# A change to a kernel

A Trainium2 kernel in raw Bass. Each change is traced through the code before it is run; then its result is given, and at the end why.

## The inputs

From the reference program:

~~~python
D_MODEL = 1024
BATCH = 1
SEQ = 256
DEPTH = 2
CHUNK = 64
N_MIXERS = 3
ALPHA = (2.0 * DEPTH) ** 0.25
BETA = (8.0 * DEPTH) ** -0.25
LN_EPS = 1e-5
RMS_EPS = 1e-6
SC_WIDTH = 3
MLA_HEADS = 8
QK_NOPE = 128
QK_ROPE = 64
V_HEAD = 128
Q_LORA = 3 * D_MODEL // 8
KV_LORA = D_MODEL // 4
ROPE_THETA = 10000.0
Q_BLOCK = 128
CONF_WIDTH = 31
D_FF = 4 * D_MODEL
N_A = len(range(0, DEPTH, N_MIXERS))
N_B = len(range(1, DEPTH, N_MIXERS))
N_C = len(range(2, DEPTH, N_MIXERS))
DEPTH_2 = 1
LEFT_CHUNKS = 8
BAND = LEFT_CHUNKS + 1
EPS = 1e-5
D_FF_2 = 2816
SSD_HEADS = 16
SSD_HEAD_DIM = 64
SSD_INNER = SSD_HEADS * SSD_HEAD_DIM
SSD_GROUPS = 2
SSD_STATE = 128
CONV_WIDTH = 4
CONV_DIM = SSD_INNER + 2 * SSD_GROUPS * SSD_STATE
ATT_HEADS = 8
ATT_HEAD_DIM = 64
ATT_INNER = ATT_HEADS * ATT_HEAD_DIM
MAX_REL = 256
MIX_WIDTH = SSD_INNER + ATT_INNER
PROJ_DIM = SSD_INNER + CONV_DIM + SSD_HEADS + 3 * ATT_INNER
_drawn_inputs = setup_inputs
def setup_inputs(seed=0):
    out = dict(first_inputs(seed))
    for name, value in second_inputs(seed + 1).items():
        if name != "x":
            out[name + "_2"] = value
    return out
def setup_inputs(seed=0):
    import zlib
    import numpy as np
    out = dict(_drawn_inputs(seed))
    spreads = {}
    factors = {'mla_g_q': 8.0,
     'mla_g_kv': 8.0,
     'ffn1_norm_2': 5.394,
     'mix_norm_2': 2.936,
     'conv_b_2': 15.315,
     'ssd_norm_2': 27.529,
     'rel_bias_2': 26.563,
     'ffn2_norm_2': 23.028,
     'final_norm_2': 22.773,
     'd_skip_2': 46.108}
    for name, (base, spread) in spreads.items():
        noise = np.random.default_rng([zlib.crc32(name.encode()), seed]).standard_normal(out[name].shape)
        drawn = base * np.exp(spread * noise) if base else spread * noise
        out[name] = __import__('jax').numpy.asarray(drawn.astype(out[name].dtype))
    for name, factor in factors.items():
        out[name] = (out[name] * factor).astype(out[name].dtype)
    return out
~~~

## The kernel

This version passes the check below. Parts that the changes do not touch are left out, as marked.

~~~python
from contextlib import ExitStack
import numpy as np
import concourse.bass as bass
from concourse import mybir
F32 = mybir.dt.float32
F32R = mybir.dt.float32r
BF16 = mybir.dt.bfloat16
ACT = mybir.ActivationFunctionType
ALU = mybir.AluOpType
AX_X = mybir.AxisListType.X
P = 128
TOKENS = 256
TILES = TOKENS // P
D = 1024
KD = D // P
HALF = 512
CHUNK_F = 256
CT = CHUNK_F // P
RING = 4
# ... lines 20 to 26 left out
D_FF = 4096
D_FF_2 = 2816
HEADS = 8
NOPE, ROPE, Q_LORA, KV_LORA = 128, 64, 384, 256
# ... lines 31 to 47 left out
ROWS = ROW_XBC_B + XT
C_ID, C_TRI, C_AFTER, C_SWAP, C_COS, C_SIN = 0, 128, 256, 384, 512, 768
C_ALL = 1024
def shape_constants():
# ... lines 52 to 57 left out
    for d in range(P):
        src, sign = (d + h, -1.0) if d % ROPE < h else (d - h, 1.0)
# ... lines 60 to 65 left out
def two_blocks(nc, t, consts, out):
    FF_CHUNKS = D_FF // CHUNK_F
    SG_CHUNKS = D_FF_2 // CHUNK_F
    SC_CHUNKS = D // CHUNK_F
    N_SC = 4 * SC_CHUNKS
    N_FF = 2 * FF_CHUNKS
    N_MLA = 4 + 4 + 2 + 4
    N_SG = 3 * SG_CHUNKS
    MLP_PASSES, GLU_PASSES = (FF_CHUNKS - 4) // 2, (SG_CHUNKS - 3) // 4
    N_HY = 2 + 1 + 6 + 4 + 4 + 6
    S_SC = 0
    DOWN = [S_SC + n for n in (9, 13, 14, 15)]
    S_FF = [S_SC + N_SC, S_SC + N_SC + N_FF + N_MLA]
    S_MLA = S_FF[0] + N_FF
    S_SG = [S_FF[1] + N_FF, S_FF[1] + N_FF + N_SG + N_HY]
    S_HY = S_SG[0] + N_SG
# ... lines 82 to 86 left out
    DQ, KV, UQ, UK, UV, WO = S_MLA, S_MLA + 2, S_MLA + 4, S_MLA + 8, S_MLA + 9, S_MLA + 10
# ... lines 88 to 95 left out
    HV, HX, HQK, HZ, HWO = S_HY, S_HY + 3, S_HY + 9, S_HY + 13, S_HY + 17
# ... lines 97 to 104 left out
    with ExitStack() as ctx:
# ... lines 106 to 112 left out
        x_tok = sb("x_tok", [P, TILES, D])
        normed = sb("normed", [P, TILES, D])
        x_parts = sb("x_parts", [P, KD, 2, TOKENS], F32R)
        xh, xl = x_parts[:, :, 0, :], x_parts[:, :, 1, :]
        hh = sb("hh", [P, 2 * CT, TOKENS], F32R)
        hl = sb("hl", [P, 2 * CT, TOKENS], F32R)
        tmp_a = sb("tmp_a", [P, HALF])
        tmp_b = sb("tmp_b", [P, HALF])
        tmp_c = sb("tmp_c", [P, HALF])
        tmp_d = sb("tmp_d", [P, HALF])
        gain = sb("gain", [P, D])
        bias = sb("bias", [P, D])
        gain2 = sb("gain2", [P, D])
        cst = sb("cst", [P, C_ALL])
        rows = sb("rows", [ROWS, P])
        cols = sb("cols", [P, ROWS])
        zeros = sb("zeros", [P, HALF], BF16)
# ... lines 130 to 139 left out
        acc = ctx.enter_context(nc.psum_tensor("acc", [P, 4, HALF], F32))
        up_banks = ctx.enter_context(nc.psum_tensor("up", [P, 4, HALF], F32))
        up = [up_banks[:, i, :] for i in range(4)]
        ident = cst[:, C_ID:C_ID + P]
        tri = cst[:, C_TRI:C_TRI + P]
        after = cst[:, C_AFTER:C_AFTER + P]
# ... lines 146 to 148 left out
        at = [0]
# ... lines 150 to 166 left out
        at[0] = 0
# ... lines 168 to 183 left out
        y_tok = normed
        z_gate = (bias, xdt_end)
        def adt_tile(tile):
# ... lines 187 to 192 stand in the diff
        first_landed, first_hi, first_lo = sem("first_landed"), sem("first_hi"), sem("first_lo")
        x_landed = [sem(f"x_landed{i}") for i in range(TILES)]
        landed = [sem(f"landed{i}") for i in range(RING)]
        hi_done, lo_done, slab_used = sem("hi_done"), sem("lo_done"), sem("slab_used")
        act_step, dve_step, pool_step = sem("act_step"), sem("dve_step"), sem("pool_step")
        cols_turned, cols_ready, pool_ready = sem("cols_turned"), sem("cols_ready"), sem("pool_ready")
        class Sems:
            def __init__(self, part, names):
                self.s = {n: sem(f"{part}_{n}") for n in names.split()}
            def __getitem__(self, n):
                return self.s[n]
        NORMS = 8
        norm = [Sems(f"norm{b}", "rows rstd tok" + " stat" * (b <= 4) + " resid squares" * (b >= 4)) if b else None for b in range(NORMS)]
        turned, operand_high, operand_low, acc_part, seeded = (
            sem("turned"), sem("operand_high"), sem("operand_low"), sem("acc_part"), sem("seeded"))
# ... lines 208 to 213 left out
        hy = Sems("hy", "rows tap0 conv xbc dt_abs dt_exp adt qk_out v_out cum_ps cum_out cum_rows cum_kept cum_wide0 cum_wide1 decays "
                        "xs_ps xs_out y_skip xdt hank bias_ready cb_ps cb_act cb seg exp seg_w y_ps off_ps off_taken "
                        "y_sum z_gate y_gated sumsq rstd y_n y_ps_t y_hi y_lo gate")
# ... lines 217 to 232 left out
        def pair(a):
            return a.rearrange("p (f n) -> p f n", f=CT)
# ... lines 235 to 248 left out
        def _(sp):
# ... lines 250 to 274 left out
            def mlp_weights(i):
                w1, w2 = up_chunks(t["ff_w1"][i]), down_chunks(t["ff_w2"][i])
                first = up_view(t["ff_w1"][i])
# ... lines 278 to 283 left out
                with sp.Fori(0, MLP_PASSES) as it:
                    for j in range(4):
                        sp.wait_ge(lo_done, 4 * it + (s + 3 + j - RING + 1))
                        chunk = 2 * it + (0, 3, 1, 4)[j]
# ... lines 288 to 382 left out
        def _(pool):
# ... lines 384 to 482 left out
        def _(act):
# ... lines 484 to 488 left out
            def copy(dst, src, **kw):
                return nc.scalar.activation(dst, src, ACT.Copy, **kw)
            def round_slab(m):
                if m >= N_SLABS:
                    return
                act.wait_ge(landed[m % RING], landed_at[m])
                if m >= RING:
                    act.wait_ge(slab_used, m - RING + 1)
                copy(weight_hi[:, m % RING, 0:width[m]], raw[:, m % RING, 0:width[m]]).then_inc(hi_done, 1)
            def round_slab_at(m, off):
# ... lines 499 to 515 stand in the diff
                copy(acc[:, n, :], x_tok[:, tile, h * HALF:(h + 1) * HALF], scale=factor).then_inc(seeded, 1)
# ... lines 517 to 524 stand in the diff
                    else:
                        act.wait_ge(slab_used, last + 1)
# ... lines 527 to 537 stand in the diff
                    nc.scalar.activation(normed[:, tile, c], x_tok[:, tile, c], ACT.Square, scale=float(D) ** -0.5,
                                         accum_out=mean_sq[:, tile, h:h + 1]).then_inc(norm[b]["squares"], 1)
            operand_hi(0)
            act.wait_ge(first_landed, 16)
            copy(columns(weight_hi, 0), columns(raw, 0)).then_inc(first_hi, 1)
            act.wait_ge(landed[0], landed_at[0])
            copy(columns(weight_hi, 1), columns(raw, 1)).then_inc(hi_done, 1)
# ... lines 545 to 583 left out
            def first_chunks(n, s, k, func, src_ready, factor):
# ... lines 585 to 595 left out
                for tile in range(TILES):
                    act.wait_ge(fresh["turned"], TILES * n + tile + 1)
# ... lines 598 to 601 left out
                round_slab(s + 5)
            def mlp_part(i, b):
# ... lines 604 to 611 stand in the diff
                round_slab(s + 6)
                with act.Fori(0, MLP_PASSES) as it:
                    for j in range(4):
                        n = s + 3 + j
                        par = j // 2
# ... lines 617 to 623 stand in the diff
                            small_out(1 - par)
                            round_slab_at(n + RING, 4 * it)
# ... lines 626 to 648 stand in the diff
                round_slab(s + 6)
                act.wait_ge(q["summed"], 2 * before + 1)
                gate()
                def chunk(off, c, j, rounded):
                    n = s + 3 + j
                    act.wait_ge(slab_used, off + (n + 1))
# ... lines 655 to 661 stand in the diff
                    act.wait_ge(slab_used, off + (n + 3))
# ... lines 663 to 666 left out
                def c_par(j):
                    return j // 3 % 2
                with act.Fori(0, GLU_PASSES) as it:
                    for j in range(0, 12, 3):
                        rounded = lambda m: round_slab_at(m, 12 * it)
                        chunk(12 * it, 4 * it + j // 3, j, rounded)
                        next_gate(12 * it, 4 * it + j // 3, j, rounded)
                n = s + N_SG - 6
                act.wait_ge(slab_used, n + 1)
# ... lines 676 to 682 stand in the diff
                act.wait_ge(q["summed"], 2 * (before + SG_CHUNKS - 1) - 1)
# ... lines 684 to 697 stand in the diff
                                     acc[:, 2 * tile, 0:Q_LORA], ACT.Square, scale=float(Q_LORA) ** -0.5,
                                     accum_out=sumsq[:, tile:tile + 1]).then_inc(mla["sumsq"], 1)
            round_slab(DQ + RING)
# ... lines 701 to 736 left out
            def attention(i, scale, maxima, prob, s_tile, t_bank, o_hi, o_tiles, lag):
# ... lines 738 to 756 left out
                def output(h):
                    if h >= lag:
                        g = h - lag
                        act.wait_ge(q["o_ps"], g + 1)
                        dst, src = o_tiles(g)
# ... lines 762 to 764 left out
            for h in range(HEADS + 3):
                output_a(h)
                heads_a(h)
                if h == 1:
                    act.wait_ge(slab_used, UV + 1)
                    copy(v_a[:, 0, :].rearrange("p (h n) -> p h n", h=2), acc[:, 0:2, :]).then_inc(mla["v0"], 1)
                if 2 <= h <= 5:
                    act.wait_ge(mla["v0"], 1)
                    act.wait_ge(mla["v1"], 1)
                    seed(h - 2, (norm[2]["tok"], 2 * TILES), ALPHA)
                if h in (6, 7):
# ... lines 776 to 788 stand in the diff
            round_slab(HV + RING)
            round_slab(HV + 1 + RING)
            act.wait_ge(hy["dt_abs"], 1)
            nc.scalar.activation(dt_work[:, 2, :], dt_work[:, 1, :], ACT.Exp).then_inc(hy["dt_exp"], 1)
            act.wait_ge(hy["rows"], 64)
# ... lines 794 to 815 left out
            def keys_queries(j):
                act.wait_ge(slab_used, HQK + j + 1)
                part = slice(CT * (j % 2), CT * (j % 2) + CT)
                src = up[2 + j % 2][:, :].rearrange("p (f n) -> p f n", f=CT)
# ... lines 820 to 873 left out
            round_slab(HZ + 3 + RING)
            round_slab(HWO + RING)
            for g in range(4):
# ... lines 877 to 888 stand in the diff
            vec = nc.vector
# ... lines 890 to 893 left out
            def rest(dst, whole, high):
                return vec.tensor_tensor(dst, whole, high.bitcast(F32), ALU.subtract)
            def split_slab(m):
                if m >= N_SLABS:
                    return
                dve.wait_ge(hi_done, m + 1)
                w = width[m]
                rest(weight_lo[:, m % RING, 0:w], raw[:, m % RING, 0:w], weight_hi[:, m % RING, 0:w])\
                    .then_inc(lo_done, 1)
# ... lines 903 to 907 left out
            def halves(a):
                return a.rearrange("p (h n) -> p h n", h=2)
            def operand_lo(b, tiles=range(TILES)):
                for tile in tiles:
                    for h in range(2):
                        g = 2 * tile + h
                        dve.wait_ge(operand_high, 4 * b + g + 1)
                        rest(xl[:, 4 * h:4 * h + 4, tile * P:(tile + 1) * P],
                             up[g][:, :].rearrange("p (k n) -> p k n", k=4),
                             xh[:, 4 * h:4 * h + 4, tile * P:(tile + 1) * P]).then_inc(operand_low, 1)
            def product_done(b, tile, h, last):
                if tile == 0:
                    dve.wait_ge(acc_part, 2 * (b - 1) + 1)
                elif h == 0:
                    dve.wait_ge(acc_part, 2 * (b - 1) + 2)
# ... lines 923 to 939 stand in the diff
                        ins = vec.scalar_tensor_tensor(x[:, c], acc[:, 2 * tile + h, :], mean_var[:, tile, 0:1], gain[:, c],
                                                       ALU.subtract, ALU.mult)
                    then(ins)
                    dve.wait_ge(norm[b]["rstd"], roots[tile])
# ... lines 944 to 949 stand in the diff
                    x = x_tok[:, tile, HALVES[h]]
                    product_done(b, tile, h, last)
                    vec.scalar_tensor_tensor(x, acc[:, n, :], factor, x, ALU.mult, ALU.add)\
                        .then_inc(norm[b]["resid"], 1)
            def rms_norm(b, row, roots, rows_landed, tiles=range(TILES), of_acc=False):
                for tile in tiles:
                    dve.wait_ge(norm[b]["rstd"], roots[tile])
                    dve.wait_ge(norm[b]["rows"], rows_landed)
                    if b == 5:
                        dve.wait_ge(norm[b]["resid"], 2 * tile + 2)
                    for h, c in enumerate(HALVES):
                        src = acc[:, 2 * tile + h, :] if of_acc else x_tok[:, tile, c]
                        vec.scalar_tensor_tensor(normed[:, tile, c], src, rstd[:, 2 + tile:3 + tile],
                                                 row[:, c], ALU.mult, ALU.mult).then_inc(norm[b]["tok"], 1)
            operand_lo(0)
            dve.wait_ge(first_hi, 1)
            rest(columns(weight_lo, 0), columns(raw, 0), columns(weight_hi, 0)).then_inc(first_lo, 1)
            dve.wait_ge(hi_done, 1)
            rest(columns(weight_lo, 1), columns(raw, 1), columns(weight_hi, 1)).then_inc(lo_done, 1)
# ... lines 969 to 1002 left out
            layer_norm(1, S_SC + N_SC - 1, 32, "tok")
# ... lines 1004 to 1009 stand in the diff
                    dve.wait_ge(fresh["act"], TILES * n + tile + 1)
                    a = (tmp_a, tmp_b)[tile][:, 0:k * P]
                    b = acc[:, tile, k * P:2 * k * P] if both else a
                    vec.tensor_tensor((tmp_c, tmp_d)[tile][:, 0:k * P], a, b, ALU.mult).then_inc(fresh["hidden"], 1)
# ... lines 1014 to 1019 left out
            def mlp_part(i):
                s, q, before = S_FF[i], mlp, i * (FF_CHUNKS - 2)
                def squared(c, par):
                    vec.tensor_tensor(pair(tmp_b[:, :]), main_part(2 * par), pair(tmp_a[:, :]), ALU.add)\
                        .then_inc(q["summed"], 1)
                    dve.wait_ge(q["summed"], c)
                    vec.scalar_tensor_tensor(tmp_c[:, :], tmp_b[:, :], 0.0, tmp_b[:, :], ALU.max, ALU.mult)\
                        .then_inc(q["squared"], 1)
                first_chunks(i, s, 4, False, q["chunk"])
                dve.wait_ge(q["small_out"], before + 1)
                squared(before + 1, 0)
                split_slab(s + 6)
                with dve.Fori(0, MLP_PASSES) as it:
                    for j in range(4):
                        n = s + 3 + j
                        par = j // 2
                        if j % 2 == 0:
                            dve.wait_ge(q["hidden_hi"], 2 * it + (before + 1 + par))
                            hidden_lo(par, tmp_c).then_inc(q["chunk"], 1)
                        else:
                            dve.wait_ge(q["small_out"], 2 * it + (before + 2 + par))
                            squared(2 * it + (before + 2 + par), 1 - par)
                        split_slab_at(n + RING, 4 * it)
                n = s + N_FF - 5
                dve.wait_ge(q["hidden_hi"], before + FF_CHUNKS - 3)
                hidden_lo(0, tmp_c).then_inc(q["chunk"], 1)
# ... lines 1046 to 1055 stand in the diff
                    dve.wait_ge(q["small_out"], n)
                    vec.tensor_tensor(pair(t[:, :]), main_part(b), pair(t[:, :]), ALU.add).then_inc(q["summed"], 1)
                def gated(c):
                    dve.wait_ge(q["gate"], c)
                    dve.wait_ge(q["summed"], 2 * c)
                    vec.tensor_tensor(tmp_d[:, :], tmp_b[:, :], tmp_c[:, :], ALU.mult).then_inc(q["hidden"], 1)
# ... lines 1062 to 1064 left out
                def chunk(c, j, split):
                    n = s + 3 + j
                    par = (j // 3 + 1) % 2
# ... lines 1068 to 1082 left out
                n, c = s + N_SG - 6, before + SG_CHUNKS - 2
                chunk(SG_CHUNKS - 3, 12 * GLU_PASSES, split_slab)
                summed(2 * c + 1, 0, tmp_a)
# ... lines 1086 to 1097 stand in the diff
            dve.wait_ge(mla["rows"], 32)
            dve.wait_ge(mla["rstd"], 1)
# ... lines 1100 to 1146 left out
            def attention(i, prob, s_bank, row_max, o_part, o_lo, o_hi, lag, late=False):
                q = att[i]
                def step(h, between=None):
# ... lines 1150 to 1161 left out
                    for g in range(max(h - lag - (late and h == HEADS), 0), h - lag + (not late or h != HEADS - 1)):
                        dve.wait_ge(q["o_hi"], g + 1)
                        dst, src = o_part(g)
# ... lines 1165 to 1168 left out
            for h in range(HEADS + 3):
                heads_a(h)
                if h == 1:
                    dve.wait_ge(slab_used, UV + 1)
                    vec.tensor_copy(halves(v_a[:, 1, :]), acc[:, 2:4, :]).then_inc(mla["v1"], 1)
                if h in (7, 8):
                    split_slab((UK, UV)[h - 7] + RING)
            split_slab(WO + RING)
            split_slab(WO + 1 + RING)
# ... lines 1178 to 1190 stand in the diff
            for tile in range(TILES):
                vec.tensor_copy(v_b[:, tile, VDT // 2:], acc[:, 2 * tile + 1, 0:ATT_INNER - VDT // 2])\
# ... lines 1193 to 1195 left out
            x_dt, neg_abs, e_dt, z_dt, z2_dt, series, dt, _, adt, exp_a = [dt_work[:, i, :] for i in range(10)]
            minus_adt = z_dt
            dve.wait_ge(hy["rows"], 64)
# ... lines 1199 to 1316 left out
            split_slab(HWO + RING)
            for g in range(4):
                tile, f = g % 2, g // 2
# ... lines 1320 to 1332 stand in the diff
        def _(pe):
            mm = nc.tensor.matmul
            def weights(m, off=0):
                pe.wait_ge(lo_done, off + (m + 1))
# ... lines 1337 to 1387 left out
            def token_block(dst, s_h, s_l, w_h, w_l, first, last):
                open_group = dict(skip_group_check=True)
                for d, h, l in zip(dst, w_h, w_l):
                    mm(d, s_h, h, start=first, stop=False, **open_group)
                    mm(d, s_h, l, start=False, stop=False, **open_group)
                for d, h in zip(dst, w_h):
                    ins = mm(d, s_l, h, start=False, stop=last, **open_group)
                return ins
# ... lines 1396 to 1402 stand in the diff
                for j in range(k_tiles):
                    if j and between:
                        between()
# ... lines 1406 to 1428 stand in the diff
                for h in range(2):
                    if b:
                        pe.wait_ge(norm[b]["tok"], 2 * tile + h + 1)
                    for j in range(4):
                        f = (4 * h + j) * P
                        ins = nc.tensor.transpose(up[2 * tile + h][:, j * P:(j + 1) * P], src[:, tile, f:f + P], ident)
                    ins.then_inc(turned, 1)
# ... lines 1436 to 1442 left out
            for c in range(SC_CHUNKS):
# ... lines 1444 to 1463 left out
                if c >= 2:
                    weights(m)
                    pe.wait_ge(sc["chunk"], c - 1)
                    pe.wait_ge(seeded, 4)
# ... lines 1468 to 1474 stand in the diff
                def pieces(j, f):
                    at = (f - k_tiles[j][0]) * n * len(dst)
                    return [(d, slice(at + i * n, at + (i + 1) * n)) for i, d in enumerate(dst)]
                for j, ks in enumerate(k_tiles):
                    weights(m + j)
                    for f in ks:
                        if f % 4 == 0:
                            pe.wait_ge(operand_high, 4 * b + 2 * tile + f // 4 + 1)
# ... lines 1483 to 1493 left out
                    if tile:
                        ins.then_inc(slab_used, 1)
# ... lines 1496 to 1502 stand in the diff
                def turn_hidden():
                    for tile in range(TILES):
                        pe.wait_ge(fresh["hidden"], TILES * n + tile + 1)
# ... lines 1506 to 1508 left out
                        ins.then_inc(fresh["turned"], 1)
                weights(s + 2)
                wide_product(s + 2, 0, turn_hidden)
# ... lines 1512 to 1518 stand in the diff
                    for j in range(4):
                        m = s + 3 + j
                        weights(m, 4 * it)
                        if j % 2:
                            wide_product(m, (2, 0)[j // 2])
                        else:
                            pe.wait_ge(q["chunk"], 2 * it + (before + 1 + j // 2))
                            down_product(m, *hidden(j // 2), CT)
                m = s + N_FF - 5
                weights(m)
                pe.wait_ge(q["chunk"], before + FF_CHUNKS - 3)
# ... lines 1530 to 1541 stand in the diff
                    weights(m, off)
                    pe.wait_ge(q["chunk"], c + (before + 2))
                    wide_product(m, 2)
                    weights(m + 1, off)
                    down_product(m + 1, *hidden(par), CT)
                def next_gate(off, c, m):
                    weights(m + 2, off)
                    pe.wait_ge(q["summed"], 2 * c + (sums + 1))
                    wide_product(m + 2, 0)
                with pe.Fori(0, GLU_PASSES) as it:
                    for j in range(4):
                        up_and_down(12 * it, 4 * it + j, s + 3 + 3 * j, j % 2)
                        next_gate(12 * it, 4 * it + j, s + 3 + 3 * j)
                m, c = s + N_SG - 6, SG_CHUNKS - 3
                weights(m)
                pe.wait_ge(q["chunk"], c + (before + 2))
                wide_product(m, 2)
                weights(m + 1)
                pe.wait_ge(q["summed"], 2 * c + (sums + 1))
                wide_product(m + 1, 0)
# ... lines 1562 to 1573 stand in the diff
                        c = k * step
                        cut = slice(tile * P, (tile + 1) * P)
                        ins = token_block([dst(tile)], xh[:, x_tile + k, cut], xl[:, x_tile + k, cut],
# ... lines 1577 to 1598 left out
            for g in range(3):
                pe.wait_ge(mla["latent"], TILES if g < 2 else 2 * TILES)
                blocks = (((0, 0), (0, 1), (1, 0), (1, 1)), ((2, 0), (2, 1)), ((0, 0), (0, 1), (1, 0), (1, 1)))[g]
                src = latent_kv if g == 2 else latent_q
# ... lines 1603 to 1659 left out
            def mla_score(h, tile, dst):
                queries, keys = slice(tile * P, (tile + 1) * P), slice(0, (tile + 1) * P)
                mm(dst, q_nope[:, h, queries], k_nope[:, h, keys], start=True, stop=False, skip_group_check=True)
                mm(dst, q_rot[:, h // 2, queries], k_rot[:, h % 2, keys], start=False, stop=False, skip_group_check=True)
# ... lines 1664 to 1670 stand in the diff
            pe.wait_ge(mla["rotated"], 6)
# ... lines 1672 to 1677 left out
            for k in range(KKV):
                for tile in range(TILES):
                    cut = slice(tile * P, (tile + 1) * P)
# ... lines 1681 to 1695 left out
            for g in range(HEADS + 1):
                if g == 1:
                    step(g, values_ready)
                elif g in (6, 8):
# ... lines 1700 to 1709 stand in the diff
            fresh_product(5, HV, VDT_K, [acc[:, n, 0:VDT // 2] for n in (2, 3)], VDT // 2, 1)
            for j in range(6):
                weights(HX + j)
# ... lines 1713 to 1799 left out
            def first_tile():
                pe.wait_ge(hy["z_gate"], 4 * TILES)
                pe.wait_ge(hy["y_sum"], 2 + 4)
                weights(HWO)
# ... lines 1804 to 1810 stand in the diff
                for n in range(2 * TILES):
# ... lines 1812 to 1819 left out
            weights(HWO + 1)
# ... lines 1821 to 1830 stand in the diff
    "mla_w_uk", "mla_w_uv", "mla_w_o", "ff_w1", "ff_w2", "ln_mix_g", "ln_mix_b", "ln_ff_g", "ln_ff_b",
# ... lines 1832 to 1847 left out
~~~

## The check

Each version is built for the chip and then run in the instruction-level simulator with its race detector on. The run must end, and the outputs must be finite and agree with the reference within bounds. A version can fail by a data race, a semaphore race, a deadlock, NaN or inf, wrong values, a read of memory that it has not written, or a refusal by the build. The simulator fills memory that was never written with NaN and refuses most reads of bytes that still belong to an earlier tile. The race detector takes semaphore waits and drains, with what follows from them, as order. Queue order serves between TensorE's matmuls and transposes, except in the row-tile case below; on another engine it does not order a compute instruction's write after an earlier compute instruction's read, whatever the distance. It also counts as data races, when nothing orders them, two engines on one PSUM bank and 32-partition quadrant, reads included; two matmuls from different row tiles of one tiling mode into one bank and quadrant; and two Pool instructions in which different Q7 cores both read or both write the same 16 partitions, the cores being counted from each operand's start partition. A wait on an engine's compute instruction covers its earlier compute instructions. Most reads of SBUF or PSUM bytes last written under another tensor's name are refused, padding included.

## Change 1, to the kernel above

~~~diff
--- before.py
+++ after.py
@@ -187,6 +187,7 @@
             return dt_work[:, 8, tile * SSD_HEADS:(tile + 1) * SSD_HEADS]
         def cum_head(tile, h):
             return dt_work[:, 4, tile * SSD_HEADS + h:tile * SSD_HEADS + h + 1]
+        end_hi, end_lo = xh[:, 0:2 * CT, P:TOKENS], xl[:, 0:2 * CT, P:TOKENS]
         head_max = sb("head_max", [P, 2, HEADS, 2])
         head_sum = sb("head_sum", [P, 2, HEADS, 2])
         ident_landed, const_landed, out_landed = sem("ident_landed"), sem("const_landed"), sem("out_landed")
@@ -499,17 +500,13 @@
                 act.wait_ge(landed[m % RING], off * (16 // RING) + landed_at[m])
                 act.wait_ge(slab_used, off + (m - RING + 1))
                 copy(weight_hi[:, m % RING, 0:width[m]], raw[:, m % RING, 0:width[m]]).then_inc(hi_done, 1)
-            def operand_hi(b, between=(), first=None):
-                for g in range(4):
-                    tile, h = g // 2, g % 2
-                    act.wait_ge(turned, 4 * b + g + 1)
-                    copy(xh[:, 4 * h:4 * h + 4, tile * P:(tile + 1) * P],
-                         up[g][:, :].rearrange("p (k n) -> p k n", k=4)).then_inc(operand_high, 1)
-                    if g == 1 and first:
-                        first()
-                    if g == 1:
-                        for m in between:
-                            round_slab(m)
+            def operand_hi(b, tiles=range(TILES)):
+                for tile in tiles:
+                    for h in range(2):
+                        g = 2 * tile + h
+                        act.wait_ge(turned, 4 * b + g + 1)
+                        copy(xh[:, 4 * h:4 * h + 4, tile * P:(tile + 1) * P],
+                             up[g][:, :].rearrange("p (k n) -> p k n", k=4)).then_inc(operand_high, 1)
             def seed(n, src_ready, factor):
                 tile, h = n // 2, n % 2
                 act.wait_ge(*src_ready)
@@ -517,8 +514,8 @@
             def keep_residual(n):
                 c = slice((n % 2) * HALF, (n % 2 + 1) * HALF)
                 copy(x_tok[:, n // 2, c], acc[:, n, :], scale=0.5).then_inc(norm[5]["resid"], 1)
-            def acc_squares(b, last, keep):
-                for n in range(2 * TILES):
+            def acc_squares(b, last, parts):
+                for n in parts:
                     tile, h = n // 2, n % 2
                     if n < 3:
                         act.wait_ge(acc_part, 2 * (b - 1) + 1 + tile)
@@ -527,11 +524,8 @@
                     nc.scalar.activation(normed[:, tile, h * HALF:(h + 1) * HALF], acc[:, n, :], ACT.Square,
                                          scale=float(D) ** -0.5, accum_out=mean_sq[:, tile, h:h + 1])\
                         .then_inc(norm[b]["squares"], 1)
-                    if keep and n in (1, 2):
-                        for m in range(2 * n - 2, n + 1):
-                            keep_residual(m)
-            def mean_squares(b):
-                for n in range(2 * TILES):
+            def mean_squares(b, parts):
+                for n in parts:
                     tile, h = n // 2, n % 2
                     c = slice(h * HALF, (h + 1) * HALF)
                     act.wait_ge(norm[b]["resid"], n + 1)
@@ -604,8 +598,10 @@
                 s, q, before = S_FF[i], mlp, i * (FF_CHUNKS - 2)
                 def small_out(par):
                     copy(pair(tmp_a[:, :]), small_part(2 * par)).then_inc(q["small_out"], 1)
-                def hidden_hi(par):
-                    copy(hh[:, CT * par:CT * par + CT, :], pair(tmp_c[:, :])).then_inc(q["hidden_hi"], 1)
+                def hidden_hi(dst):
+                    copy(dst, pair(tmp_c[:, :])).then_inc(q["hidden_hi"], 1)
+                def end_hidden_hi():
+                    copy(end_hi, tmp_c[:, :].rearrange("p (k n) -> p k n", k=2 * CT)).then_inc(q["hidden_hi"], 1)
                 first_chunks(i, s, 4, ACT.Relu, (norm[b]["tok"], 2 * TILES), ALPHA)
                 act.wait_ge(slab_used, s + 3)
                 small_out(0)
@@ -617,7 +613,7 @@
                         if j % 2 == 0:
                             round_slab_at(n + RING, 4 * it)
                             act.wait_ge(q["squared"], 2 * it + (before + 1 + par))
-                            hidden_hi(par)
+                            hidden_hi(hh[:, CT * par:CT * par + CT, :])
                         else:
                             act.wait_ge(slab_used, 4 * it + (n + 1))
                             act.wait_ge(q["summed"], 2 * it + (before + 1 + par))
@@ -626,23 +622,23 @@
                 n = s + N_FF - 5
                 round_slab(n + RING)
                 act.wait_ge(q["squared"], before + FF_CHUNKS - 3)
-                hidden_hi(0)
+                hidden_hi(hh[:, 0:CT, :])
                 act.wait_ge(slab_used, n + 2)
                 act.wait_ge(q["summed"], before + FF_CHUNKS - 3)
                 small_out(1)
+                act.wait_ge(q["squared"], before + FF_CHUNKS - 2)
+                end_hidden_hi()
                 round_slab(n + 1 + RING)
-                act.wait_ge(slab_used, n + 3)
-                act.wait_ge(q["squared"], before + FF_CHUNKS - 2)
-                hidden_hi(1)
-                round_slab(n + 2 + RING)
             def glu_part(i, b):
                 s, q, before = S_SG[i], glu, i * (SG_CHUNKS - 1)
                 def small_out(dst, b):
                     copy(pair(dst[:, :]), small_part(b)).then_inc(q["small_out"], 1)
                 def gate():
                     nc.scalar.activation(tmp_c[:, :], tmp_a[:, :], ACT.Silu).then_inc(q["gate"], 1)
-                def hidden_hi(par):
-                    copy(hh[:, CT * par:CT * par + CT, :], pair(tmp_d[:, :])).then_inc(q["hidden_hi"], 1)
+                def hidden_hi(dst):
+                    copy(dst, pair(tmp_d[:, :])).then_inc(q["hidden_hi"], 1)
+                def end_hidden_hi():
+                    copy(end_hi, tmp_d[:, :].rearrange("p (k n) -> p k n", k=2 * CT)).then_inc(q["hidden_hi"], 1)
                 first_chunks(2 + i, s, CT, ACT.Silu, (norm[b]["resid"], 2 * TILES), 2.0)
                 act.wait_ge(slab_used, s + 3)
                 small_out(tmp_a, 0)
@@ -655,7 +651,8 @@
                     small_out(tmp_b, 2)
                     rounded(n + RING)
                     act.wait_ge(q["hidden"], c + (before + 1))
-                    hidden_hi((c_par(j) + 1) % 2)
+                    par = (c_par(j) + 1) % 2
+                    hidden_hi(hh[:, CT * par:CT * par + CT, :])
                     rounded(n + 1 + RING)
                 def next_gate(off, c, j, rounded):
                     n = s + 3 + j
@@ -676,7 +673,7 @@
                 small_out(tmp_b, 2)
                 round_slab(n + RING)
                 act.wait_ge(q["hidden"], before + SG_CHUNKS - 2)
-                hidden_hi(1)
+                hidden_hi(hh[:, CT:2 * CT, :])
                 act.wait_ge(slab_used, n + 2)
                 small_out(tmp_a, 0)
                 round_slab(n + 1 + RING)
@@ -684,14 +681,18 @@
                 gate()
                 act.wait_ge(slab_used, n + 3)
                 small_out(tmp_b, 2)
+                act.wait_ge(q["hidden"], before + SG_CHUNKS - 1)
+                end_hidden_hi()
                 round_slab(n + 2 + RING)
-                act.wait_ge(q["hidden"], before + SG_CHUNKS - 1)
-                act.wait_ge(slab_used, n + 4)
-                hidden_hi(0)
-                round_slab(n + 3 + RING)
-            operand_hi(1, [S_FF[0] + 2])
+            operand_hi(1, [0])
+            round_slab(S_FF[0] + 2)
+            operand_hi(1, [1])
             mlp_part(0, 1)
-            operand_hi(2, [S_MLA + 2, S_MLA + 3])
+            round_slab(S_MLA + 1)
+            operand_hi(2, [0])
+            round_slab(S_MLA + 2)
+            round_slab(S_MLA + 3)
+            operand_hi(2, [1])
             act.wait_ge(slab_used, DQ + 2)
             for tile in range(TILES):
                 nc.scalar.activation((tmp_a, tmp_b)[tile][:, 0:Q_LORA],
@@ -776,13 +777,28 @@
                     round_slab((UK, UV)[h - 6] + RING)
             round_slab(WO + RING)
             round_slab(WO + 1 + RING)
-            operand_hi(3, [S_FF[1] + 2])
+            operand_hi(3, [0])
+            round_slab(S_FF[1] + 2)
+            operand_hi(3, [1])
             mlp_part(1, 3)
-            mean_squares(4)
-            operand_hi(4, [S_SG[0] + 2])
+            round_slab(S_SG[0] + 1)
+            mean_squares(4, (0, 1))
+            operand_hi(4, [0])
+            round_slab(S_SG[0] + 2)
+            mean_squares(4, (2, 3))
+            operand_hi(4, [1])
             glu_part(0, 4)
-            acc_squares(5, S_HY - 1, True)
-            operand_hi(5, [S_HY + 2, S_HY + 3], lambda: keep_residual(3))
+            acc_squares(5, S_HY - 1, (0, 1))
+            keep_residual(0)
+            keep_residual(1)
+            round_slab(S_HY + 1)
+            operand_hi(5, [0])
+            round_slab(S_HY + 2)
+            for n in (2, 3):
+                acc_squares(5, S_HY - 1, [n])
+                keep_residual(n)
+            round_slab(S_HY + 3)
+            operand_hi(5, [1])
             for tile in range(TILES):
                 act.wait_ge(slab_used, HV + 3)
                 copy(v_b[:, tile, 0:VDT // 2], acc[:, 2 * tile, 0:VDT // 2]).then_inc(hy["v_out"], 1)
@@ -877,12 +893,16 @@
                 act.wait_ge(hy["y_ps_t"], g + 1)
                 copy(xh[:, 4 * (g // 2):4 * (g // 2) + 4, (g % 2) * P:(g % 2 + 1) * P],
                      up[g][:, :].rearrange("p (k n) -> p k n", k=4)).then_inc(hy["y_hi"], 1)
-            for j in (1, 2, 3):
+            for j in (1, 2):
                 round_slab(HWO + j + RING)
-            mean_squares(6)
-            operand_hi(6, [S_SG[1] + 2])
+            mean_squares(6, (0, 1))
+            round_slab(S_SG[1] + 1)
+            operand_hi(6, [0])
+            mean_squares(6, (2, 3))
+            round_slab(S_SG[1] + 2)
+            operand_hi(6, [1])
             glu_part(1, 6)
-            acc_squares(7, S_SG[1] + N_SG - 1, False)
+            acc_squares(7, S_SG[1] + N_SG - 1, range(4))
         @block.vector
         def _(dve):
             steps = [0]
@@ -923,17 +943,19 @@
                 else:
                     dve.wait_ge(slab_used, last + 1)
             HALVES = (slice(0, HALF), slice(HALF, D))
-            def layer_norm(b, last, rows_landed, ready, middle=None, roots=(1, 2)):
+            def layer_norm(b, last, rows_landed, ready, behind_first=None, before_sum=None, behind_sum=None, roots=(1, 2)):
                 for tile in range(TILES):
                     x = x_tok[:, tile, :]
                     for h, c in enumerate(HALVES):
+                        if tile and h and before_sum:
+                            before_sum()
                         product_done(b, tile, h, last)
                         ins = vec.bn_stats(stat[:, tile, h, :], acc[:, 2 * tile + h, :])
                     then(ins)
                     vec.bn_aggr(mean_var[:, tile, :], stat[:, tile, :, :].rearrange("p a b -> p (a b)"))\
                         .then_inc(norm[b]["stat"], 1)
-                    if tile and middle:
-                        middle()
+                    if tile and behind_sum:
+                        behind_sum()
                     dve.wait_ge(norm[b]["rows"], rows_landed)
                     dve.wait_ge(norm[b]["stat"], tile + 1)
                     for h, c in enumerate(HALVES):
@@ -944,6 +966,8 @@
                     for c in HALVES:
                         vec.scalar_tensor_tensor(x[:, c], x[:, c], rstd[:, tile:tile + 1], bias[:, c],
                                                  ALU.mult, ALU.add).then_inc(norm[b][ready], 1)
+                    if tile == 0 and behind_first:
+                        behind_first()
             def add_product(b, last, factor, parts=range(2 * TILES)):
                 for n in parts:
                     tile, h = n // 2, n % 2
@@ -1004,6 +1028,8 @@
             operand_lo(1)
             def hidden_lo(par, whole):
                 return rest(hl[:, CT * par:CT * par + CT, :], pair(whole[:, :]), hh[:, CT * par:CT * par + CT, :])
+            def end_rest(whole):
+                return rest(end_lo, whole[:, :].rearrange("p (k n) -> p k n", k=2 * CT), end_hi)
             def first_chunks(n, s, k, both, ready):
                 split_slab(s + 2)
                 for tile in range(TILES):
@@ -1046,10 +1072,9 @@
                 split_slab(n + RING)
                 dve.wait_ge(q["small_out"], before + FF_CHUNKS - 2)
                 squared(before + FF_CHUNKS - 2, 1)
+                dve.wait_ge(q["hidden_hi"], before + FF_CHUNKS - 2)
+                end_rest(tmp_c).then_inc(q["chunk"], 1)
                 split_slab(n + 1 + RING)
-                dve.wait_ge(q["hidden_hi"], before + FF_CHUNKS - 2)
-                hidden_lo(1, tmp_c).then_inc(q["chunk"], 1)
-                split_slab(n + 2 + RING)
             def glu_part(i):
                 s, q, before = S_SG[i], glu, i * (SG_CHUNKS - 1)
                 def summed(n, b, t):
@@ -1086,12 +1111,11 @@
                 split_slab(n + 1 + RING)
                 summed(2 * c + 2, 2, tmp_b)
                 gated(c + 1)
+                dve.wait_ge(q["hidden_hi"], c + 1)
+                end_rest(tmp_d).then_inc(q["chunk"], 1)
                 split_slab(n + 2 + RING)
-                dve.wait_ge(q["hidden_hi"], c + 1)
-                hidden_lo(0, tmp_d).then_inc(q["chunk"], 1)
-                split_slab(n + 3 + RING)
             mlp_part(0)
-            layer_norm(2, S_MLA - 1, 32, "tok", lambda: operand_lo(2, [0]))
+            layer_norm(2, S_MLA - 1, 32, "tok", lambda: split_slab(S_MLA + 1), behind_sum=lambda: operand_lo(2, [0]))
             operand_lo(2, [1])
             split_slab(S_MLA + 2)
             split_slab(S_MLA + 3)
@@ -1178,13 +1202,17 @@
             layer_norm(3, WO + 3, 32, "tok")
             operand_lo(3)
             mlp_part(1)
-            layer_norm(4, S_SG[0] - 1, 48, "resid", lambda: rms_norm(4, gain2[:, :], (2, 4), 48, [0]), (1, 3))
+            layer_norm(4, S_SG[0] - 1, 48, "resid", lambda: split_slab(S_SG[0] + 1),
+                       lambda: rms_norm(4, gain2[:, :], (2, 4), 48, [0]), roots=(1, 3))
+            operand_lo(4, [0])
             rms_norm(4, gain2[:, :], (2, 4), 48, [1])
-            operand_lo(4)
+            operand_lo(4, [1])
             glu_part(0)
-            rms_norm(5, gain[:, :], (1, 2), 16, of_acc=True)
+            rms_norm(5, gain[:, :], (1, 2), 16, [0], of_acc=True)
+            split_slab(HV + 1)
             operand_lo(5, [0])
             split_slab(HV + 2)
+            rms_norm(5, gain[:, :], (1, 2), 16, [1], of_acc=True)
             split_slab(HV + 3)
             operand_lo(5, [1])
             dve.wait_ge(slab_used, HV + 3)
@@ -1320,13 +1348,15 @@
                 dve.wait_ge(hy["y_hi"], g + 1)
                 rest(xl[:, 4 * f:4 * f + 4, tile * P:(tile + 1) * P], up[g][:, :].rearrange("p (k n) -> p k n", k=4),
                      xh[:, 4 * f:4 * f + 4, tile * P:(tile + 1) * P]).then_inc(hy["y_lo"], 1)
-            for j in (1, 2, 3):
+            for j in (1, 2):
                 split_slab(HWO + j + RING)
-            add_product(6, HWO + 5, 1.0, range(3))
+            add_product(6, HWO + 5, 1.0, (0, 1))
             rms_norm(6, gain[:, :], (1, 2), 16, [0])
-            add_product(6, HWO + 5, 1.0, [3])
+            split_slab(S_SG[1] + 1)
+            add_product(6, HWO + 5, 1.0, (2, 3))
+            operand_lo(6, [0])
             rms_norm(6, gain[:, :], (1, 2), 16, [1])
-            operand_lo(6)
+            operand_lo(6, [1])
             glu_part(1)
             rms_norm(7, gain[:, :], (1, 2), 16, of_acc=True)
         @block.tensor
@@ -1396,7 +1426,7 @@
             def down_block(m, s_h, s_l, j, tile, halves, first, last):
                 cut = slice(tile * P, (tile + 1) * P)
                 c = [slice(j * D + h * HALF, j * D + (h + 1) * HALF) for h in halves]
-                return token_block([acc[:, 2 * tile + h, :] for h in halves], s_h(j)[:, cut], s_l(j)[:, cut],
+                return token_block([acc[:, 2 * tile + h, :] for h in halves], s_h(j, cut), s_l(j, cut),
                                    [weight_hi[:, m % RING, x] for x in c], [weight_lo[:, m % RING, x] for x in c],
                                    first, last)
             def down_product(m, s_h, s_l, k_tiles, between=None):
@@ -1406,23 +1436,28 @@
                     for tile in range(TILES):
                         ins = down_block(m, s_h, s_l, j, tile, (0, 1), False, False)
                 ins.then_inc(slab_used, 1)
-            def last_products(b, k_tiles, slabs):
-                for tile, halves in ((0, (0, 1)), (1, (0,)), (1, (1,))):
-                    for n, (m, s_h, s_l, ready) in enumerate(slabs):
-                        if tile == 0:
-                            weights(m)
-                            ready()
-                        for j in range(k_tiles):
-                            ins = down_block(m, s_h, s_l, j, tile, halves, False, (n, j) == (len(slabs) - 1, k_tiles - 1))
-                        if tile and halves == (1,):
-                            ins.then_inc(slab_used, 1)
-                    if halves != (1,):
-                        ins.then_inc(acc_part, 1)
+            def last_products(b, k_tiles, slabs, before=None, turn=None):
+                def run(tile, n, halves, last):
+                    m, s_h, s_l, _ = slabs[n]
+                    for j in range(k_tiles):
+                        if tile and (n, halves[0], j) == before:
+                            turn()
+                        ins = down_block(m, s_h, s_l, j, tile, halves, False, last and j == k_tiles - 1)
+                    return ins
+                end = len(slabs) - 1
+                for n, (m, _, _, ready) in enumerate(slabs):
+                    weights(m)
+                    ready()
+                    ins = run(0, n, (0, 1), n == end)
+                ins.then_inc(acc_part, 1)
+                for n in range(end):
+                    run(1, n, (0, 1), False).then_inc(slab_used, 1)
+                run(1, end, (0,), True).then_inc(acc_part, 1)
+                run(1, end, (1,), True).then_inc(slab_used, 1)
             def hidden(par, j0=0):
-                return (lambda j: hh[:, CT * par + j0 + j, :]), (lambda j: hl[:, CT * par + j0 + j, :])
-            def keep_warm(n):
-                for _ in range(n):
-                    mm(up[3][:, :], zeros[:, 0:P], zeros[:, :], start=True, stop=True)
+                return (lambda j, cut: hh[:, CT * par + j0 + j, cut]), (lambda j, cut: hl[:, CT * par + j0 + j, cut])
+            def end_hidden():
+                return (lambda j, cut: end_hi[:, TILES * j + cut.start // P, :]), (lambda j, cut: end_lo[:, TILES * j + cut.start // P, :])
             def turn_tile(b, src, tile):
                 if b == 0:
                     pe.wait_ge(x_landed[tile], 16)
@@ -1468,7 +1503,7 @@
                     down_product(m, *hidden(c % 2), CT)
                     m += 1
             last_products(1, CT, [(m + j, *hidden(j), lambda c=SC_CHUNKS - 1 + j: pe.wait_ge(sc["chunk"], c))
-                                  for j in range(2)])
+                                  for j in range(2)], (1, 1, 1), lambda: turn_tile(1, x_tok, 0))
             def fresh_product(b, m, k_tiles, dst, n, tile, middle=lambda: None):
                 open_group = dict(skip_group_check=True)
                 cut = slice(tile * P, (tile + 1) * P)
@@ -1496,7 +1531,6 @@
                 return ins
             BY_FOUR = (range(0, 4), range(4, KD))
             def first_chunks(n, b, src, s, k, ready):
-                turn_tile(b, src, 0)
                 fresh_product(b, s, BY_FOUR, [acc[:, 0, :]], HALF, 0, lambda: turn_tile(b, src, 1))\
                     .then_inc(fresh["sum"], 1)
                 fresh_product(b, s, BY_FOUR, [acc[:, 1, :]], HALF, 1)
@@ -1512,7 +1546,7 @@
                 pe.wait_ge(seeded, 4 * SEEDS[n] + 4)
                 pe.wait_ge(*ready)
             SEEDS = (1, 3, 4, 5)
-            def mlp_part(i, b, src):
+            def mlp_part(i, b, src, at, turn):
                 s, q, before = S_FF[i], mlp, i * FF_CHUNKS
                 first_chunks(i, b - 1, src, s, 4, (q["chunk"], before + 2))
                 with pe.Fori(0, MLP_PASSES) as it:
@@ -1530,12 +1564,9 @@
                 down_product(m, *hidden(0), CT)
                 weights(m + 1)
                 wide_product(m + 1, 2)
-                weights(m + 2)
-                pe.wait_ge(q["chunk"], before + FF_CHUNKS - 2)
-                down_product(m + 2, *hidden(1), CT)
-                last_products(b, CT, [(m + 3, *hidden(0), lambda: pe.wait_ge(q["chunk"], before + FF_CHUNKS - 1)),
-                                      (m + 4, *hidden(1), lambda: pe.wait_ge(q["chunk"], before + FF_CHUNKS))])
-            def glu_part(i, b, src):
+                last_products(b, CT, [(m + 2 + n, *rows, lambda c=before + FF_CHUNKS - 2 + n: pe.wait_ge(q["chunk"], c))
+                                      for n, rows in enumerate((hidden(1), hidden(0), end_hidden()))], at, turn)
+            def glu_part(i, b, src, at=None, turn=None):
                 s, q, before, sums = S_SG[i], glu, i * (SG_CHUNKS + 1), 2 * i * (SG_CHUNKS - 1)
                 first_chunks(2 + i, b - 1, src, s, CT, (q["chunk"], before + 2))
                 def up_and_down(off, c, m, par):
@@ -1562,12 +1593,9 @@
                 weights(m + 2)
                 pe.wait_ge(q["summed"], 2 * c + (sums + 2))
                 wide_product(m + 2, 2)
-                weights(m + 3)
-                down_product(m + 3, *hidden(0), CT)
-                last_products(b, CT, [(m + 4, *hidden(1), lambda: pe.wait_ge(q["chunk"], before + SG_CHUNKS)),
-                                      (m + 5, *hidden(0), lambda: pe.wait_ge(q["chunk"], before + SG_CHUNKS + 1))])
-            mlp_part(0, 2, x_tok)
-            turn_tile(2, x_tok, 0)
+                last_products(b, CT, [(m + 3 + n, *rows, lambda c=before + SG_CHUNKS - 1 + n: pe.wait_ge(q["chunk"], c))
+                                      for n, rows in enumerate((hidden(0), hidden(1), end_hidden()))], at, turn)
+            mlp_part(0, 2, x_tok, (2, 0, 0), lambda: turn_tile(2, x_tok, 0))
             def token_product(m, dst, n, step, k_tiles, x_tile, first, last, tiles=range(TILES)):
                 for tile in tiles:
                     for k in range(k_tiles):
@@ -1664,7 +1692,7 @@
                 return mm(dst[:, tile * P + P - ATTN_CHUNK:tile * P + P], mask_row[:, :], mask_ones[:, :], start=False,
                           stop=True, skip_group_check=True)
             def latent_rows(c):
-                return (lambda j: xh[:, CT * c + j, :]), (lambda j: xl[:, CT * c + j, :])
+                return (lambda j, cut: xh[:, CT * c + j, cut]), (lambda j, cut: xl[:, CT * c + j, cut])
             def heads_out(c):
                 pe.wait_ge(att[0]["o_lo"], CT * c + 2)
             pe.wait_ge(pool_ready, 4)
@@ -1700,10 +1728,11 @@
                     step(g, lambda: first_rows((g - 6) // 2))
                 else:
                     step(g)
-            last_products(3, CT, [(WO + c, *latent_rows(c), lambda c=c: heads_out(c)) for c in (2, 3)])
-            mlp_part(1, 4, x_tok)
-            glu_part(0, 5, normed)
-            turn_tile(5, normed, 0)
+            last_products(3, CT, [(WO + c, *latent_rows(c), lambda c=c: heads_out(c)) for c in (2, 3)],
+                          (1, 1, 1), lambda: turn_tile(3, x_tok, 0))
+            mlp_part(1, 4, x_tok, None, None)
+            turn_tile(4, normed, 0)
+            glu_part(0, 5, normed, (1, 0, 1), lambda: turn_tile(5, normed, 0))
             pe.wait_ge(norm[5]["resid"], TILES)
             fresh_product(5, HV, VDT_K, [acc[:, n, 0:VDT // 2] for n in (0, 1)], VDT // 2, 0, lambda: turn_tile(5, normed, 1))
             pe.wait_ge(norm[5]["resid"], 2 * TILES)
@@ -1804,7 +1833,7 @@
                 pe.wait_ge(att[1]["o_lo"], 4)
                 first_rows_of(0)
             def head_rows(c):
-                return (lambda j: hh[:, CT * c + j, :]), (lambda j: hl[:, CT * c + j, :])
+                return (lambda j, cut: hh[:, CT * c + j, cut]), (lambda j, cut: hl[:, CT * c + j, cut])
             step(HEADS - 1)
             step(HEADS, first_tile)
             def turn_y():
@@ -1821,10 +1850,10 @@
             pe.wait_ge(att[1]["o_lo"], HEADS)
             down_product(HWO + 1, *head_rows(1), CT, between=turn_y)
             pe.wait_ge(hy["y_lo"], 2)
-            for c in range(2):
-                weights(HWO + 2 + c)
-                down_product(HWO + 2 + c, *latent_rows(c), CT)
-            last_products(6, CT, [(HWO + 2 + c, *latent_rows(c), lambda: pe.wait_ge(hy["y_lo"], 4)) for c in (2, 3)])
+            weights(HWO + 2)
+            down_product(HWO + 2, *latent_rows(0), CT)
+            last_products(6, CT, [(HWO + 2 + c, *latent_rows(c), lambda c=c: pe.wait_ge(hy["y_lo"], 4 if c > 1 else 2))
+                                  for c in (1, 2, 3)], (2, 0, 0), lambda: turn_tile(6, normed, 0))
             glu_part(1, 7, normed)
 _NAMES = [
     "x", "sc_w_in", "sc_conv_w", "sc_w_out", "mla_w_dq", "mla_g_q", "mla_w_uq", "mla_w_dkv", "mla_g_kv",
~~~

### Trace

1. Hunks in order.
- New views `end_hi`, `end_lo`: `xh`/`xl` k-tiles 0..3, tokens 128..255.
- ACT: `operand_hi` takes `tiles`; `acc_squares` and `mean_squares` take `parts`. The last hidden chunk of both MLP and GLU goes to `end_hi`. Slab roundings are redistributed around the norms.
- DVE: `layer_norm` gains `behind_first`, `before_sum`, `behind_sum`. `end_rest` writes `end_lo`; splits and norms are interleaved per tile.
- PE: row getters take `cut`. `last_products` is reordered, may hold three slabs, and calls `turn` inside. `keep_warm` is gone. `first_chunks` no longer turns tile 0. Bodies 1, 2, 3, 5 and 6 turn tile 0 inside `last_products`; body 4 turns it afterwards.

2. Layout of the end chunk. `tmp_c` is 2 x 256 per partition, seen as 4 x 128, so k = 2*f + token half. PE reads `end_hi[:, TILES * j + cut.start // P, :]`: j=1, tile 1 gives k=3, which is feature tile 1, tokens 128..255. It matches. The low part uses the same view, and each operand is [P,128] float32r in SBUF. The shapes are legal for ACT, DVE and PE.

3. Does `end_hi` overwrite the block input while a wide product still reads `xh`? MLP: `n = s+27`, and the last wide product is slab n+1. ACT has `act.wait_ge(slab_used, n + 2)` before `end_hidden_hi()`. GLU: the last wide product is n+2 (`wide_product(m + 2, 2)`), and ACT waits `slab_used, n + 3`. DVE writes `end_lo` only after `hidden_hi`, which carries ACT's wait. Closed by those waits.

4. Chunk counts, MLP. `first_chunks` gives 2, six passes give 12, `hidden_lo(0, ...)` makes 15, `end_rest` makes 16. PE waits 14, 15, 16 for slabs n+2, n+3, n+4 with `hidden(1), hidden(0), end_hidden()`. The loop uses chunks 1..12 and slab n uses 13 on `hidden(0)`. Chunk 15 rewrites `hh` half 0, so is slab n done? `round_slab(n + RING)` just before waits `slab_used >= n+1`. Yes. `hidden_hi` totals 12+1+1 = 14 = FF_CHUNKS-2, as awaited.

5. GLU: `first_chunks` 2, passes 8, `chunk(8)` makes 11, end makes 12. PE waits 10, 11, 12 with hidden 0, 1, end. Final ordinary write is `hh[:, CT:2 * CT, :]`, half 1, read by m+4. Its previous reader is c=7 at slab s+25; `round_slab(n + RING)` with n=s+27 waits beyond it. `hidden_hi` reaches 10 per part = `c + 1`. Closed.

6. `last_products`, three slabs a, b, c. Tile 0 runs all three and `acc_part` rises. Tile 1 runs a (slab_used+1), b (slab_used+1), c half 0 (`acc_part`), c half 1 (slab_used+1). Each slab is counted once, in order. Bank acc[2] is complete at the second `acc_part`, acc[3] at the last `slab_used`; `product_done` waits exactly these. DVE reads acc[0], acc[1] while PE writes banks 2 and 3. No bank is shared.

7. Do the early turns deadlock? Body 2, `(2,0,0)`: PE has finished tile 1 of a and b, then waits `norm[2]["tok"]` 1, 2. DVE tile 0 needs `acc_part` 3, rows and rstd. Its splits before that end at n+5, whose rounding waits `slab_used` n+2. ACT then does `round_slab(S_MLA + 1)`, which waits `slab_used` n+3, given by a's tile 1 ahead of the turn. DVE's `behind_first` split follows. `operand_lo(2, [0])` runs in tile 1 after the sums, when PE has passed the turn. No cycle.

8. Body 5, `(1, 0, 1)`: ACT squares 0, 1, keeps 0, 1 (resid 2), and rounds S_HY+1 on slab S_HY-3, used before the turn. DVE `rms_norm(5, ..., [0])` needs rstd 1 and resid 2. Would rstd 1 wait for all four squares? The Pool lines are left out. `roots` (1, 2) is one count per tile, and body 6 formerly normalised tile 0 before part 3 was added, so there Pool cannot need four. For body 5 it remains slightly open.

9. Body 5 continued: ACT rounds S_HY+2 on slab S_HY-2, whose tile 1 part holds the turn; PE has passed it, since ACT already got `turned`. Squares 2 wait `acc_part` 10, squares 3 the last slab. DVE splits HV+2 before `rms_norm` tile 1. PE overwrites acc[0], acc[1] after resid 2 and tok 2, so both ACT and DVE readers are done; acc[2], acc[3] likewise after resid 4, with tile 1 turned on tok 4.

10. Body 4: the sixth positional argument is `before_sum`, so `rms_norm(4, ..., [0])` runs between the two `bn_stats` of tile 1. It needs rstd 2, from squares 2, from resid 2, all tile 0 work. ACT first rounds S_SG[0]+1, which needs only the first tile 1 slab. rstd order 1,2,3,4 fits `roots=(1, 3)` and (2, 4). Its read of `x_tok` follows DVE's own write through the ACT and rstd chain, a real wait. The statistics of half 0 are still covered by `then(ins)` on half 1. `operand_lo(4, [0])` needs `turn_tile(4, normed, 0)`, which needs tok 2 only. ACT's parts 2, 3 then follow resid 3, 4, and `rms_norm` tile 1 follows those. Closes.

11. Body 6: slab HWO+3 now belongs to `last_products`. `round_slab(HWO + 2 + RING)` needs `slab_used` HWO+3, given by `down_product(HWO + 2, ...)`. `S_SG[1] + 1` needs HWO+4, given by tile 1 of the first of three. ACT gets parts 0, 1 from `add_product(6, ..., (0, 1))`; part 2 comes after the split. The y rows: slab HWO+3 reads k 2, 3 with `y_lo` 2 (f=0, both tiles), the others wait 4. Correct.

12. Do early `operand_hi(b, [0])` writes race with tile 1 products? They write `xh` tokens 0..127. For bodies 3 and 6 the remaining products read `latent_rows(c)` with tile 1's cut, tokens 128..255; for 2 and 5, `end_hi` holds even its tile 0 part in columns 128..255. Disjoint. Tile 1's operand waits for `turned` of tile 1, after every product; the Trainium skill says MATMULs complete in program order.

13. Banks: turns write `up[0]`, `up[1]`. Behind an MLP or GLU part, their last readers, `small_out` and `squared`/`summed`, precede the norm's tok, on which the turn waits. DVE reads `up[g]` after `operand_high`. Ordered.

14. Turns per body: 1, 2, 3, 5 and 6 turn tile 0 once inside `last_products`, and 4 turns it explicitly. `first_chunks` keeps only tile 1. `turned` stays 4b+g+1. Body 1 and 3 turn at `(1, 1, 1)`, reached in `run(1, end, (1,))`. S_FF+2 is rounded after `operand_hi(…, [0])` and needs the first tile 1 slab only.

15. Row loads sit on left-out Pool lines. Some splits, such as S_MLA+1, now come after a wait on rows; a row load held behind a slab load needing that split would hang. No printed line shows it. `keep_warm` has no printed caller.

16. Forecast: the riskiest new access is `end_hi` over live `xh`, closed by `act.wait_ge(slab_used, n + 2)` and `n + 3`, with the column split protecting tile 0. The residual risk is a hang through unseen SP or Pool order. A pass is expected.

Verdict before the run: it passes the check (chance of passing: 83 in 100).

### Result

The version passed the check. It also gave the right result on a Trainium2 chip.

## Why change 1 passed

A near version failed with a data race:

~~~text
PsumBankConflict: PSUM bank conflict (core 0): DVE READ(acc) and the earlier Activation READ(acc) both use PSUM bank 0, partitions 0-31, and nothing orders them: the earlier instruction is Activation instruction #354 and engine DVE is only synchronized with Activation instructions through #353.
Prior Instruction I-1474 : ACT Activation out=[dt.float32@x_tok_set:[[2048, 128], [1, 512]]] in=[dt.float32@acc_set:[[2048, 128], [1, 512]], 0, 0.5, 0] func=ActivationFunctionType.Copy  update:S[norm5_resid]++1
[cut]
~~~

From that version to this one:

~~~diff
--- before.py
+++ after.py
@@ -795,7 +795,7 @@
             operand_hi(5, [0])
             round_slab(S_HY + 2)
-            acc_squares(5, S_HY - 1, (2, 3))
-            keep_residual(2)
-            keep_residual(3)
+            for n in (2, 3):
+                acc_squares(5, S_HY - 1, [n])
+                keep_residual(n)
             round_slab(S_HY + 3)
             operand_hi(5, [1])
@@ -980,4 +980,6 @@
                     dve.wait_ge(norm[b]["rstd"], roots[tile])
                     dve.wait_ge(norm[b]["rows"], rows_landed)
+                    if b == 5:
+                        dve.wait_ge(norm[b]["resid"], 2 * tile + 2)
                     for h, c in enumerate(HALVES):
                         src = acc[:, 2 * tile + h, :] if of_acc else x_tok[:, tile, c]
~~~

The easiest break is body 5, where ACT and DVE both read `acc` directly. For tile 0 the new ACT order is squares 0 and 1, then `keep_residual(0)` and `keep_residual(1)`. Because `rstd` can depend only on the squares, waiting for it leaves the two keeps uncovered. DVE's `rms_norm(5, ..., [0], of_acc=True)` then reads the same banks.

The line that orders them is `dve.wait_ge(norm[b]["resid"], 2 * tile + 2)` under `if b == 5`: 2 for tile 0, 4 for tile 1. It already stands in the passing kernel, and this change keeps it.

The near version lacks it. Its message names a DVE read of `acc` bank 0 against ACT #354, a Copy with scale 0.5 into `x_tok_set` that raises `norm5_resid`. That is `keep_residual(0)`, and DVE is synchronised only through #353, likely the last square before it. The interleaving of squares and keeps for parts 2 and 3 is not what orders this pair.

The deciding rule is that two engines on one PSUM bank and quadrant collide, reads included. The message and the check state it, and the Trainium skill's PSUM page measures it on trn2, ScalarE read with VectorE read among the pairs.

The trace in hindsight. The forecast was right. Steps 3 to 7 carry most of the pass: the recount gives MLP chunks 14, 15, 16, GLU chunks 10, 11, 12, and the `slab_used` waits n + 2 and n + 3 before `end_hi`.

Step 8 met the decisive wait, "needs rstd 1 and resid 2", but used it only for progress. Neither it nor step 9 asked whether ACT's keeps and DVE's norm read one bank together.

Steps 8 and 15 rested in part on left-out Pool lines; the result settles both doubts about a hang in the simulator, and the chip run gave the right result too.

To carry over. When a norm is split per tile and two engines read the same PSUM bank, check that the reader's wait covers the other engine's last read of that bank, not only the statistic it produced earlier.
